# A change to a kernel

A Trainium2 kernel in Tile. Each change is traced through the code before it is run; then its result is given, and at the end why.

## The inputs

From the reference program:

~~~python
D_MODEL = 1024
BATCH = 1
SEQ = 256
DEPTH = 2
HEAD_DIM = 64
Q_BLOCK = 128
MIX_W = 256
N_BRANCH = 4
SB_HEADS = 4
NSA_HEADS = 4
NSA_GATES = 3
CMP_LEN = 32
CMP_STRIDE = 16
SEL_LEN = 64
SEL_TOPK = 16
WINDOW = 512
RET_HEADS = 4
RET_CHUNK = 128
GLA_HEADS = 4
GLA_DK = 32
GLA_DV = 64
GLA_LOWRANK = 16
GLA_TAU = 16.0
GLA_CHUNK = 64
PEER_HEADS = 8
N_KEYS = 128
N_EXPERTS = N_KEYS * N_KEYS
PEER_TOPK = 16
PEER_QDIM = 256
PEER_BLOCK = 128
DN_ALPHA = (2 * DEPTH) ** 0.25
DN_BETA = (8 * DEPTH) ** -0.25
LN_EPS = 1e-5
NEG = -1e30
IN_WIDTHS = (
    MIX_W, MIX_W, MIX_W,
    NSA_HEADS * HEAD_DIM,
    HEAD_DIM, HEAD_DIM, HEAD_DIM, HEAD_DIM, HEAD_DIM, HEAD_DIM,
    NSA_HEADS * NSA_GATES,
    MIX_W, MIX_W, MIX_W, MIX_W,
    GLA_HEADS * GLA_DK, GLA_HEADS * GLA_DK,
    GLA_HEADS * GLA_DV, GLA_HEADS * GLA_DV,
    GLA_LOWRANK,
    N_BRANCH * D_MODEL,
)
IN_TOTAL = sum(IN_WIDTHS)
kernel_name = 'hybrid_sb_nsa_ret_gla_peer_deepnorm'
def setup_inputs(seed: int = 0) -> dict:
    key = jax.random.key(seed)
    ks = jax.random.split(key, 24)
    f32 = jnp.float32
    L = DEPTH
    def nrm(k, shape, scale):
        return jax.random.normal(k, shape, f32) * scale
    return {
        'x': nrm(ks[0], (BATCH, SEQ, D_MODEL), 1.0),
        'ln_in_g': 1.0 + nrm(ks[1], (D_MODEL,), 0.02),
        'ln_in_b': nrm(ks[2], (D_MODEL,), 0.02),
        'w_in': nrm(ks[3], (L, D_MODEL, IN_TOTAL), D_MODEL ** -0.5),
        'nsa_cmp_pos': nrm(ks[4], (L, CMP_LEN, HEAD_DIM), 0.1),
        'nsa_cmp_wk': nrm(ks[5], (L, CMP_LEN * HEAD_DIM, HEAD_DIM), (CMP_LEN * HEAD_DIM) ** -0.5),
        'nsa_cmp_wv': nrm(ks[6], (L, CMP_LEN * HEAD_DIM, HEAD_DIM), (CMP_LEN * HEAD_DIM) ** -0.5),
        'ret_gn_g': 1.0 + nrm(ks[7], (L, MIX_W), 0.02),
        'ret_gn_b': nrm(ks[8], (L, MIX_W), 0.02),
        'gla_w_alpha': nrm(ks[9], (L, GLA_LOWRANK, GLA_HEADS * GLA_DK), GLA_LOWRANK ** -0.5),
        'gla_b_alpha': nrm(ks[10], (L, GLA_HEADS * GLA_DK), 0.1),
        'gla_norm_g': 1.0 + nrm(ks[11], (L, GLA_HEADS * GLA_DV), 0.02),
        'w_branch': nrm(ks[12], (L, N_BRANCH, MIX_W, D_MODEL), DN_BETA * MIX_W ** -0.5),
        'w_out': nrm(ks[13], (L, D_MODEL, D_MODEL), DN_BETA * D_MODEL ** -0.5),
        'ln1_g': 1.0 + nrm(ks[14], (L, D_MODEL), 0.02),
        'ln1_b': nrm(ks[15], (L, D_MODEL), 0.02),
        'peer_wq': nrm(ks[16], (L, D_MODEL, PEER_HEADS * PEER_QDIM), D_MODEL ** -0.5),
        'peer_keys': nrm(ks[17], (L, PEER_HEADS, 2, N_KEYS, PEER_QDIM // 2), (PEER_QDIM // 2) ** -0.5),
        'peer_u': nrm(ks[18], (L, N_EXPERTS, D_MODEL), D_MODEL ** -0.5),
        'peer_v': nrm(ks[19], (L, N_EXPERTS, D_MODEL), DN_BETA * PEER_HEADS ** -0.5),
        'ln2_g': 1.0 + nrm(ks[20], (L, D_MODEL), 0.02),
        'ln2_b': nrm(ks[21], (L, D_MODEL), 0.02),
    }
def setup_inputs(seed=0):
    import zlib
    import numpy as np
    out = dict(_drawn_inputs(seed))
    spreads = {}
    factors = {'nsa_cmp_pos': 5.289,
     'ret_gn_g': 25.381,
     'ret_gn_b': 25.373,
     'gla_w_alpha': 4.853,
     'gla_b_alpha': 8.0,
     'gla_norm_g': 24.595,
     'nsa_cmp_wk': 3.246}
    for name, (base, spread) in spreads.items():
        noise = np.random.default_rng([zlib.crc32(name.encode()), seed]).standard_normal(out[name].shape)
        drawn = base * np.exp(spread * noise) if base else spread * noise
        out[name] = jnp.asarray(drawn.astype(out[name].dtype))
    for name, factor in factors.items():
        out[name] = (out[name] * factor).astype(out[name].dtype)
    return out
~~~

## The kernel

This version passes the check below. Parts that the changes do not touch are left out, as marked.

~~~python
import math
from contextlib import ExitStack, nullcontext
import numpy as np
import concourse.bass as bass
import concourse.tile as tile
from concourse import mybir
from concourse._compat import with_exitstack
F32 = mybir.dt.float32
F32R = mybir.dt.float32r
BF16 = mybir.dt.bfloat16
I32 = mybir.dt.int32
U32 = mybir.dt.uint32
# ... lines 13 to 16 left out
P = 128
S = 256
D = 1024
ND = D // P
DEPTH = 2
ALPHA = (2 * DEPTH) ** 0.25
EPS = 1e-5
NEG = -1e30
NB = 128
RUNS = [16, 8, 5, 4, 3, 2, 2, 2] + [1] * 8
# ... lines 27 to 36 stand in the diff
    COFF[_n] = (_o, _w)
    _o += _w
CWID = _o
def make_consts():
    c = np.zeros((P, CWID), np.float64)
    def put(name, a):
        o, w = COFF[name]
# ... lines 44 to 63 stand in the diff
        m = 1 << j
        ref = (t_ // (2 * m)) * 2 * m + m - 1
        upper = (t_ // m) % 2 == 1
        glat[:, j] = np.where(upper, (s_ > ref) & (s_ <= t_), (s_ > t_) & (s_ <= ref)) / 16.0
# ... lines 68 to 84 stand in the diff
    for h in range(4):
        for k in range(15):
            sel[k, h * 32 + k] = 1.0
    put("sel", sel)
    put("ones", np.ones((P, 128)))
    masks = np.zeros((P, 7, 64), np.int32)
    for j in range(7):
        m = 1 << j
        full = ((s_ // (2 * m)) == (t_ // (2 * m))) & ((s_ // m) % 2 == 0)
        masks[:, j] = full[:, (i // m) % 2 == 1]
    iota = np.tile(np.arange(128, dtype=np.float32), (P, 1))
    small = np.concatenate([np.eye(P, dtype=np.float32), iota], axis=1)
    return c.astype(np.float32), masks.reshape(P, 7 * 64), small
def lay_out(x, ln_in_g, ln_in_b, w_in, nsa_cmp_pos, nsa_cmp_wk, nsa_cmp_wv, ret_gn_g, ret_gn_b,
            gla_w_alpha, gla_b_alpha, gla_norm_g, w_branch, w_out, ln1_g, ln1_b,
            peer_wq, peer_keys, peer_u, peer_v, ln2_g, ln2_b):
    A = lambda v: np.ascontiguousarray(np.asarray(v))
    w_in = A(w_in)
    L = w_in.shape[0]
# ... lines 104 to 106 left out
    cols += r(256, 256) + r(0, 256)
    cols += r(1024, 64) + r(1088, 64) + r(1152, 64) + r(1280, 64)
    cols += r(768, 256) + r(1676, 256) + r(1420, 256) + r(2188, 256) + r(2956, 256)
    assert len(cols) == N_T * P
    cols += r(3228, 4096)
    wt = w_in[:, :, cols].reshape(L, ND, P, N_T + 32, P).transpose(0, 3, 2, 1, 4)
    c1 = r(512, 256) + r(1932, 256)
    c2 = r(2700, 256) + r(1216, 64) + r(1344, 64) + r(1408, 12) + r(3212, 16)
    wn1 = w_in[:, :, c1].reshape(L, 4, 2, P, 512).transpose(0, 1, 3, 2, 4)
# ... lines 116 to 122 stand in the diff
    wq = A(peer_wq).reshape(L, ND, P, 16, P).transpose(0, 3, 2, 1, 4)
    keys = A(peer_keys).transpose(0, 4, 1, 2, 3).reshape(L, P, 16, P)
    u = A(peer_u).reshape(L, NB, P, ND, P).transpose(0, 1, 4, 3, 2)
    v = A(peer_v).reshape(L, NB, P, D)
    consts, masks, small = make_consts()
    d = dict(
        x=A(x).reshape(S, D), ln_in_g=A(ln_in_g), ln_in_b=A(ln_in_b), wt=wt, wn1=wn1, wn2=wn2, pos=pos, wk=wk, wv=wv,
        chan=chan, walpha=A(gla_w_alpha), balpha=A(gla_b_alpha).reshape(L, 1, P),
        wbr=A(w_branch).reshape(L, 4, 2, P, D), wout=A(w_out).reshape(L, ND, P, D),
        ln1_g=A(ln1_g), ln1_b=A(ln1_b), wq=wq, keys=keys, u=u, v=v, ln2_g=A(ln2_g), ln2_b=A(ln2_b),
        consts=consts, masks=masks, small=small,
    )
    return {k: np.ascontiguousarray(a) for k, a in d.items()}
@with_exitstack
def trunk(ctx: ExitStack, tc: tile.TileContext, a: dict, out: bass.AP):
    nc = tc.nc
    L = a["wt"].shape[0]
    mm = nc.tensor.matmul
    act = nc.scalar.activation
    tt = nc.vector.tensor_tensor
    ts = nc.vector.tensor_scalar
    stt = nc.vector.scalar_tensor_tensor
    root = ctx.enter_context(tc.tile_pool(name="root", bufs=1))
    stream = ctx.enter_context(tc.tile_pool(name="stream", bufs=3))
# ... lines 147 to 149 left out
    tiny = ctx.enter_context(tc.tile_pool(name="tiny", bufs=2))
    small = root.tile([P, 256], F32, name="small")
    nc.sync.dma_start(small, a["small"])
    identr = small[:, 0:128]
# ... lines 154 to 159 left out
    xh = root.tile([P, ND, S], F32R, name="xh")
    xl = root.tile([P, ND, S], F32R, name="xl")
    def bank(name):
        return psr.tile([P, 512], F32, tag="rot", name=name)
    def abank(name):
        return psa.tile([P, 512], F32, tag="att", name=name)
    def two(name):
        return psb[0].tile([P, 2, 512], F32, tag="two", name=name)
    def split(raw, hi, lo, pool=False):
        act(hi, raw, AF.Copy)
        if pool:
            nc.gpsimd.tensor_tensor(lo, raw, hi.bitcast(F32), op=ALU.subtract)
        else:
            last_lo[0] = tt(lo, raw, hi.bitcast(F32), op=ALU.subtract)
    last_lo, last_mm, ln_end = [None], [None], [None]
    def unit(src, shape=(P, D), pool=False, where=None):
        raw = stream.tile(list(shape), F32, tag="raw", name="raw")
        nc.sync.dma_start(raw, src)
        hi = (where or stream).tile(list(shape), F32R, tag="hi", name="hi")
        lo = (where or stream).tile(list(shape), F32R, tag="lo", name="lo")
        split(raw, hi, lo, pool)
        return hi, lo
    def three(o, ah, al, bh, bl, start, stop):
# ... lines 183 to 190 stand in the diff
        v = tiny.tile(shape, F32, tag=tag + "v", name=tag + "v")
        nc.gpsimd.tensor_scalar(v, var, EPS, None, op0=ALU.add)
        nc.gpsimd.tensor_tensor(v, v, mhalf[:, :shape[1]], op=ALU.pow)
        return v
    def layer_norm(get, g_src, b_src, pool, last=None):
        g = pool.tile([P, D], F32, tag="lng", name="lng", bufs=1)
        b = pool.tile([P, D], F32, tag="lnb", name="lnb", bufs=1)
        for t_, s_ in ((g, g_src), (b, b_src)):
            nc.sync.dma_start(t_, bass.AP(tensor=s_.tensor, offset=s_.offset, ap=[[0, P], [1, D]]))
        def block(tb):
# ... lines 201 to 208 left out
            for k in range(2):
                c = slice(k * 512, k * 512 + 512)
# ... lines 211 to 231 left out
    def natural(y, parts, first, last, tbs=(0, 1)):
        for tb, half in ((0, None), (1, 0), (1, 1)):
            if tb not in tbs:
                continue
            sl = slice(tb * P, (tb + 1) * P)
            for n, (ah, al, hi, lo) in enumerate(parts):
                for h in ((0, 1) if half is None else (half,)):
                    hs = slice(h * 512, h * 512 + 512)
                    o = y[tb][h]
                    mm(o, ah[:, sl], hi[:, hs], start=first and n == 0, stop=False)
                    mm(o, ah[:, sl], lo[:, hs], start=False, stop=False)
                    mm(o, al[:, sl], hi[:, hs], start=False, stop=last and n == len(parts) - 1)
    def accumulators(es, name):
        py = es.enter_context(tc.tile_pool(name=name, bufs=1, space=PSUM, reuse_waits="tile"))
        return [[py.tile([P, 512], F32, name=f"y{tb}{h}") for h in range(2)] for tb in range(2)]
    def mixing(l):
        with ExitStack() as es:
            mg = es.enter_context(tc.tile_pool(name=f"mg{l}", bufs=1, side="right"))
            mix = mg.tile([P, ND, S], F32, name="mix")
            eb = es.enter_context(ExitStack())
# ... lines 252 to 257 stand in the diff
                    tblock(a["wt"][l, b0 + j], o[:, j * S:(j + 1) * S])
                act(dst, o[:, :n * S].rearrange("p (j t) -> p j t", j=n) if n > 1 else o[:, :S], func, scale=scale)
            def new(name, n=2):
                return at.tile([P, n, S] if n > 1 else [P, S], F32, name=name)
            v1 = at.tile([P, 2, 512], F32, name="v1")
            v2 = at.tile([P, 2, 412], F32, name="v2")
            def nchunk(src, dst, w, guard=False):
                o2 = two("o_n")
                for ks_ in ((0, 1), (2, 3)):
                    us = []
                    for k2 in ks_:
                        with tc.issue_after(ln_end[0].ins) if guard and k2 else nullcontext():
                            us.append(unit(src[l, k2], (P, 2, w)))
                    for tb in range(2):
                        sl = slice(tb * P, (tb + 1) * P)
                        o = o2[:, tb, :w]
                        for k2, (hi, lo) in zip(ks_, us):
                            for j in range(2):
                                k = 2 * k2 + j
                                mm(o, xh[:, k, sl], hi[:, j, :], start=k == 0, stop=False)
# ... lines 278 to 293 stand in the diff
                return t_
            oT = {}
            def out_split(n, src):
                hi = at.tile([P, 2, S], F32R, tag="oh", name="oh", bufs=2)
                lo = at.tile([P, 2, S], F32R, tag="ol", name="ol", bufs=2)
                split(src, hi, lo)
                oT[n] = (hi, lo)
            gates = {}
            def gate_blocks(n):
                g = at.tile([P, ND, S], F32, tag="gates", name="gates", bufs=2)
                for j in range(4):
                    o = bank("o_m")
                    for i in range(2):
                        tblock(a["wt"][l, N_T + 8 * n + 2 * j + i], o[:, i * S:(i + 1) * S])
                    act(g[:, 2 * j:2 * j + 2, :], o.rearrange("p (j t) -> p j t", j=2), AF.Copy)
# ... lines 309 to 315 stand in the diff
                    o = bank("o_p")
                    for i in range(2):
                        d = 2 * dp + i
                        for c in range(2):
                            hi, lo = us[c]
                            three(o[:, i * S:(i + 1) * S], hi[:, d * P:(d + 1) * P], lo[:, d * P:(d + 1) * P],
                                  oh[:, c, :], ol[:, c, :], c == 0, c == 1)
                    ov = o.rearrange("p (j t) -> p j t", j=2)
                    g_ = gates[n][:, 2 * dp:2 * dp + 2, :]
                    m_ = mix[:, 2 * dp:2 * dp + 2, :]
                    if not first:
                        tt(m_, ov, g_, op=ALU.mult)
                    else:
                        tt(g_, ov, g_, op=ALU.mult)
                        (nc.gpsimd.tensor_tensor if n != 2 else tt)(m_, m_, g_, op=ALU.add)
                first.append(n)
            def stick_breaking():
                ob = abank("ob")
                obv = ob.rearrange("p (j t) -> p j t", j=2)
                for hb in range(2):
                    z = two("z")
                    for par in range(2):
                        rows = slice(64 * par, 64 * par + 64)
                        mm(z[:, par, 0:256], sbk[rows, hb, 0:128], sbq[rows, hb, :], start=True, stop=True)
                        mm(z[:, par, 256:384], sbk[rows, hb, 128:256], sbq[rows, hb, 128:256], start=False, stop=True, skip_group_check=True)
                    zv = z[:, :, 0:384]
                    e = tmp.tile([P, 2, 384], F32, tag="sbe", name="sbe")
                    act(e, zv, AF.Abs)
                    act(e, e, AF.Exp, scale=-1.0)
                    act(e, e, AF.Ln, bias=onec)
                    sp = tmp.tile([P, 2, 384], F32, tag="sbsp", name="sbsp")
                    stt(sp, zv, 0.0, e, op0=ALU.max, op1=ALU.add)
                    for q in (0, 256):
                        tt(sp[:, :, q:q + P], sp[:, :, q:q + P], C("sbmask")[:, None, :].to_broadcast([P, 2, P]), op=ALU.mult)
                    for par in range(2):
                        mm(z[:, par, 0:256], C("negtri"), sp[:, par, 0:256], start=False, stop=False, skip_group_check=True)
# ... lines 352 to 359 stand in the diff
                        vv = lambda sb: v1[:, sb, h * 64:(h + 1) * 64]
                        mm(obv[rows, hb, :], vv(0), w[:, par, 0:256], start=True, stop=False)
                        mm(obv[rows, hb, 128:256], vv(1), w[:, par, 256:384], start=False, stop=True)
                out_split(0, obv)
            def nsa():
                blk = []
                for src, nm in ((kc0, "bk"), (vc0, "bv")):
                    b_ = at.tile([P, 16, 15], F32, name=nm)
                    sv = src.rearrange("p (b i j) -> p b i j", b=16, i=8)
                    for j in range(2):
                        rows = slice(64 * j, 64 * j + 64)
                        for i1 in range(2):
                            tt(b_[rows, 8 * i1:8 * i1 + 8, :].rearrange("p i c -> p c i"),
                               sv[rows, i1:i1 + 15, :, j],
                               pos[rows, None, 8 * i1:8 * i1 + 8].to_broadcast([64, 15, 8]), op=ALU.add)
# ... lines 375 to 383 stand in the diff
                vc = at.tile([15, 64], F32, name="vc")
                act(vc, cv[:15, :64], AF.Copy)
                cr = abank("cr")
                mm(cr[:, :64], C("sel")[:15, :], vc, start=True, stop=True)
                vbd = at.tile([P, 2, P], F32, name="vbd")
                nc.vector.memset(vbd, 0.0)
                for h in range(4):
                    act(vbd[32 * h:32 * h + 32, h // 2, (h % 2) * 64:(h % 2) * 64 + 64], cr[32 * h:32 * h + 32, :64], AF.Copy)
                ce = two("ce")
                E, O = ce[:, 0, :], ce[:, 1, :]
                pc = at.tile([P, 2, 4, 32], F32, name="pc")
                nc.vector.memset(pc, 0.0)
                for tb in range(2):
                    for h in range(4):
                        base, hb = (h % 2) * 64, h // 2
                        rows = slice(base, base + 64)
                        bk = (E, O)[h % 2]
                        c0 = (tb * 2 + hb) * 16
                        mm(bk[:, c0:c0 + 15], nq[rows, hb, tb * P:(tb + 1) * P], kcT[rows, :], start=True, stop=True)
                cb = C("cmpb").rearrange("p (b h c) -> p b h c", b=2, h=4)
                for par, bk in enumerate((E, O)):
                    tt(pc[:, :, par::2, 0:15], bk[:, 0:64].rearrange("p (b h c) -> p b h c", b=2, h=2)[:, :, :, 0:15],
                       cb[:, :, par::2, :], op=ALU.add)
                pcv = pc.rearrange("p b h c -> p (b h) c")
                mx = tiny.tile([P, 8], F32, tag="cmx", name="cmx")
                nc.vector.tensor_reduce(mx, pcv[:, :, 0:15], axis=AX.X, op=ALU.max)
                tt(pcv[:, :, 0:15], pcv[:, :, 0:15], mx[:, :, None].to_broadcast([P, 8, 15]), op=ALU.subtract)
                act(pcv[:, :, 0:15], pcv[:, :, 0:15], AF.Exp)
                sm = tiny.tile([P, 8], F32, tag="csm", name="csm")
                nc.vector.tensor_reduce(sm, pcv[:, :, 0:15], axis=AX.X, op=ALU.add)
                nc.vector.reciprocal(sm, sm)
                smv = sm.rearrange("p (b h) -> p b h", b=2)
                tt(smv, smv, ng[:, :, 0::3], op=ALU.mult)
                tt(smv, smv, C("anyc")[:, :, None].to_broadcast([P, 2, 4]), op=ALU.mult)
                tt(pcv[:, :, 0:15], pcv[:, :, 0:15], sm[:, :, None].to_broadcast([P, 8, 15]), op=ALU.mult)
                pt = abank("cpt")
                for tb in range(2):
                    nc.tensor.transpose(pt[:, tb * P:(tb + 1) * P], pc[:, tb].rearrange("p h c -> p (h c)"), ident)
                pcT = at.tile([P, S], F32, name="pcT")
                act(pcT, pt[:, :S], AF.Copy)
                ob = abank("nob")
# ... lines 425 to 431 stand in the diff
                        w_ = (tb + 1) * P
                        sc = tmp.tile([P, 4, w_], F32, tag=f"w{2 * tb + 2}", name="nsc")
                        bk = two("nse")
                        bv_ = bk.rearrange("p r (j s) -> p r j s", j=2)
                        for par in range(2):
# ... lines 437 to 449 stand in the diff
                        for sb in range(tb + 1):
                            bk = abank("npt")
                            for h in range(4):
                                nc.tensor.transpose(bk[:, h * P:(h + 1) * P], sc[:, h, sb * P:(sb + 1) * P], ident)
                            act(pT[:, sb, :, tb * P:(tb + 1) * P], bk.rearrange("p (h t) -> p h t", h=4), AF.Copy)
                    for par in range(2):
                        vv = lambda sb: v2[:, sb, 256 + 64 * br:320 + 64 * br]
                        mm(obv[par * 64:par * 64 + 64, :, :], vv(0), pT[:, 0, par::2, :], start=False, stop=False, skip_group_check=True)
                        mm(obv[par * 64:par * 64 + 64, :, 128:256], vv(1), pT[:, 1, par::2, 128:256], start=False, stop=br == 1, skip_group_check=True)
                out_split(1, obv)
            def finish(n, og, sil_t, gi, bi):
                pt = abank("fpt")
                for tb in range(2):
                    for c in range(2):
                        nc.tensor.transpose(pt[:, (c * 2 + tb) * P:(c * 2 + tb + 1) * P], og[:, tb, c * P:(c + 1) * P], ident)
                y = tmp.tile([P, 2, S], F32, tag="fy", name="fy")
                ptv = pt.rearrange("p (c t) -> p c t", c=2)
                for c in range(2):
                    if bi is not None:
                        ts(y[:, c], ptv[:, c], chan[:, gi, c:c + 1], chan[:, bi, c:c + 1], op0=ALU.mult, op1=ALU.add)
                    else:
                        ts(y[:, c], ptv[:, c], chan[:, gi, c:c + 1], None, op0=ALU.mult)
                tt(y, y, sil_t, op=ALU.mult)
                out_split(n, y)
            def retention():
                dc = C("ret").rearrange("p (h t) -> p h t", h=4)
                o = abank("ro")
                ov = o.rearrange("p (b h d) -> p b h d", b=2, h=4)
                for hb in range(2):
                    z = two("rz")
                    for par in range(2):
                        rows = slice(64 * par, 64 * par + 64)
# ... lines 482 to 488 stand in the diff
                        mm(ov[:, 0, h, :], w[:, par, 0:128], vv(0), start=True, stop=True)
                        mm(ov[:, 1, h, :], w[:, par, 128:256], vv(0), start=True, stop=False)
                        mm(ov[:, 1, h, :], w[:, par, 256:384], vv(1), start=False, stop=True)
                og = tmp.tile([P, 2, 4, 64], F32, tag="og", name="og")
                act(og, ov, AF.Copy)
                ogv = og.rearrange("p b h d -> p (b h) d")
                st = tiny.tile([P, 8, 6], F32, tag="rst", name="rst")
                mv = tiny.tile([P, 8, 2], F32, tag="rmv", name="rmv")
# ... lines 497 to 500 left out
                tt(ogv, ogv, mv[:, :, 0:1].to_broadcast([P, 8, 64]), op=ALU.subtract)
                tt(ogv, ogv, rs[:, :, None].to_broadcast([P, 8, 64]), op=ALU.mult)
                return lambda: finish(2, og.rearrange("p b h d -> p b (h d)"), silr, 0, 1)
            def gla():
                x0 = abank("ga")
                for tb in range(2):
                    sl = slice(tb * P, (tb + 1) * P)
                    mm(x0[:, sl], lrT[:, sl], wal, start=True, stop=False)
                    mm(x0[:, sl], C("ones")[:1, :], bal, start=False, stop=True)
# ... lines 510 to 517 left out
                for tb in range(2):
                    sl = slice(tb * P, (tb + 1) * P)
# ... lines 520 to 547 left out
                for hp in range(2):
                    hs = (2 * hp, 2 * hp + 1)
                    for tb in range(2):
                        sl = slice(tb * P, (tb + 1) * P)
# ... lines 552 to 566 left out
                    for tb in range(2):
                        place(big, 64 * tb, tb, hs, 6)
                    act(atto[:, 2 * hp:2 * hp + 2, :], big[:, :, P:2 * P], AF.Copy)
                o = abank("go")
                ov = o.rearrange("p (b h d) -> p b h d", b=2, h=4)
                for h in range(4):
                    vv = lambda sb: v2[:, sb, h * 64:(h + 1) * 64]
                    mm(ov[:, 0, h, :], atts[0][:, h, :], vv(0), start=True, stop=True)
                    mm(ov[:, 1, h, :], atts[1][:, h, :], vv(1), start=True, stop=False)
                    mm(ov[:, 1, h, :], atto[:, h, :], vv(0), start=False, stop=True)
                sq = tmp.tile([P, 8, 64], F32, tag="w2", name="gsq")
                act(sq, o.rearrange("p (g d) -> p g d", g=8), AF.Square)
                ms = tiny.tile([P, 8], F32, tag="gms", name="gms")
                nc.vector.tensor_reduce(ms, sq, axis=AX.X, op=ALU.add)
                ts(ms, ms, 1.0 / 64, None, op0=ALU.mult)
                rs = rsqrt_eps(ms, [P, 8], "gn")
                og = tmp.tile([P, 2, 4, 64], F32, tag="og", name="og2")
                tt(og.rearrange("p b h d -> p (b h) d"), o.rearrange("p (g d) -> p g d", g=8),
                   rs[:, :, None].to_broadcast([P, 8, 64]), op=ALU.mult)
                return lambda: finish(3, og.rearrange("p b h d -> p b (h d)"), silg, 2, None)
# ... lines 587 to 626 stand in the diff
            for nm, src, r0 in (("kc0", kv, 0), ("vc0", kv, 64), ("ks", kk, 0), ("kw", kk, 64)):
                t_ = new(nm, 1)
                for q in (0, 64):
                    nc.sync.dma_start(t_[q:q + 64, :], src[r0:r0 + 64, :])
                halves[nm] = t_
# ... lines 632 to 642 stand in the diff
                merge(m)
            merge(2)
            eb.close()
            mg2 = es.enter_context(tc.tile_pool(name=f"mg2{l}", bufs=1, reuse_waits="tile"))
            mh = mg2.tile([P, ND, S], F32R, name="mh")
            ml = mg2.tile([P, ND, S], F32R, name="ml")
# ... lines 649 to 657 stand in the diff
                ln(tb)
    def experts(l, last):
        with ExitStack() as es:
            ep = es.enter_context(tc.tile_pool(name=f"ep{l}", bufs=1, reuse_waits="tile"))
            eb = es.enter_context(ExitStack())
            bp0 = eb.enter_context(tc.tile_pool(name=f"bp{l}", bufs=1, side="right", reuse_waits="tile"))
            B0 = bp0.tile([P, NB // 2, S], F32, name="B0")
            i1T = ep.tile([P, S], BF16, name="i1T")
            i2T = ep.tile([P, S], BF16, name="i2T")
            gT = ep.tile([P, 3, S], BF16, name="gT")
            Q = NB // 4
            def expert_act(e2, B, pool):
                o = bank("o_u")
                for i in range(2):
                    tblock(a["u"][l, 2 * e2 + i], o[:, i * S:(i + 1) * S], pool and i == 1)
                j = e2 % Q
                act(B[:, 2 * j:2 * j + 2, :], o.rearrange("p (j t) -> p j t", j=2), AF.Gelu)
            with ExitStack() as es2:
                kp = es2.enter_context(tc.tile_pool(name=f"kp{l}", bufs=1, reuse_waits="tile"))
# ... lines 677 to 679 left out
                def advance(budget):
                    with tc.issue_after(last_lo[0].ins):
# ... lines 682 to 685 left out
                def top16(v_, i_, s_, n, tag):
                    def first():
                        nc.vector.max(v_[:, 0:8], s_)
                        nc.vector.max_index(i_[:, 0:8], v_[:, 0:8], s_)
                    def second():
                        s2 = kp.tile([P, n], F32, tag=tag, name=tag, bufs=2)
                        nc.vector.match_replace(s2, v_[:, 0:8], s_, -3e38)
                        nc.vector.max(v_[:, 8:16], s2)
                        nc.vector.max_index(i_[:, 8:16], v_[:, 8:16], s2)
                    return [(0.4 if n > 64 else 0.25, first), (0.6 if n > 64 else 0.35, second)]
                for g in range(4):
                    kt = kp.tile([P, 4, P], F32, tag="kt", name="kt", bufs=2)
                    nc.sync.dma_start(kt, a["keys"][l, :, 4 * g:4 * g + 4, :])
                    sb_ = [abank("s0"), abank("s1")]
                    for jp in range(2):
# ... lines 701 to 714 stand in the diff
                        for j in range(4):
                            h, p_ = (4 * g + j) // 2, j % 2
                            steps += top16(tv[:, tb, h, p_, :], ti[:, tb, h, p_, :], sc[:, j, :], P, "s2")
                tf = kp.tile([P, 2, 8, 2, 16], F32, name="tf")
                tfv = tf.rearrange("p b h s k -> p (b h) s k")
                tvv = tv.rearrange("p b h s k -> p (b h) s k")
                df = kp.tile([P, 16, 2, 16], F32, name="df")
                cv = kp.tile([P, 16, NCAND], F32, name="cv")
                bv = kp.tile([P, 16, 16], F32, name="bv")
                bp = kp.tile([P, 16, 16], U32, name="bp")
                mx = kp.tile([P, 16], F32, name="mx")
                full = lambda n: kp.tile([P, 16, 16], F32, name=n)
                pos, rank, f1, f2 = full("bpf"), full("rank"), full("f1"), full("f2")
                def prep():
                    nc.vector.tensor_copy(tf, ti)
                    tt(df[:, :, :, 1:16], tfv[:, :, :, 1:16], tfv[:, :, :, 0:15], op=ALU.subtract)
                def cand(dst, src, o, a0, na, nb_):
                    return lambda: tt(dst[:, :, o:o + na * nb_].rearrange("p g (i j) -> p g i j", i=na),
                                      src[:, :, 0, a0:a0 + na, None].to_broadcast([P, 16, na, nb_]),
                                      src[:, :, 1, None, 0:nb_].to_broadcast([P, 16, na, nb_]), op=ALU.add)
# ... lines 735 to 789 left out
                e2 = 0
# ... lines 791 to 799 left out
            ep2 = es.enter_context(tc.tile_pool(name=f"ep2{l}", bufs=1, reuse_waits="tile"))
# ... lines 801 to 847 left out
            vq = es.enter_context(tc.tile_pool(name=f"vq{l}", bufs=4, side="right", reuse_waits="tile"))
# ... lines 849 to 855 left out
        for tb in range(2):
            nc.sync.dma_start(xin[:, tb, :], a["x"][tb * P:(tb + 1) * P, :])
        ln0 = layer_norm(lambda tb, k: xin[:, tb, k * 512:(k + 1) * 512], a["ln_in_g"], a["ln_in_b"], p0)
        for tb in range(2):
# ... lines 860 to 876 left out
~~~

## The check

Each version is built for the chip and then run in the instruction-level simulator with its race detector on. The run must end, and the outputs must be finite and agree with the reference within bounds. A version can fail by a data race, a semaphore race, a deadlock, NaN or inf, wrong values, a read of memory that it has not written, or a refusal by the build. The simulator fills memory that was never written with NaN and refuses most reads of bytes that still belong to an earlier tile. Tile gives a tile its slot at its first write; tiles of one tag take their slots in the order in which the code first writes them, while other ready work may be reordered; a deadlock over slots is found when the kernel is built.

## Change 1, to the kernel above

~~~diff
--- before.py
+++ after.py
@@ -27,10 +27,13 @@
 NCAND = sum(RUNS)
 N_T = 18
 _parts = [
-    ("ident", 128), ("sbmask", 128), ("sbbias", 384), ("negtri", 128), ("negones", 128),
-    ("ret", 4 * 384), ("glat", 9 * 128), ("nsab", 4 * 256), ("cmpb", 2 * 4 * 15), ("anyc", 2),
-    ("sel", 128), ("ones", 128),
+    ("glat", 9 * 128), ("ones", 128),
+    ("sbmask", 128), ("sbbias", 128), ("negtri", 128), ("negones", 128),
+    ("nd", 256), ("cmpb", 2 * 4 * 15), ("anyc", 2), ("sel", 128),
+    ("ret", 4 * 256),
 ]
+GROUPS = {"a": ("glat", "ones"), "b": ("sbmask", "sbbias", "negtri", "negones"),
+          "c": ("nd", "cmpb", "anyc", "sel"), "d": ("ret",)}
 COFF = {}
 _o = 0
 for _n, _w in _parts:
@@ -44,20 +47,17 @@
         c[: a.shape[0], o:o + w] = a.reshape(a.shape[0], w)
     i = np.arange(P)
     s_, t_ = i[:, None], i[None, :]
-    put("ident", np.eye(P))
     strict = (s_ < t_).astype(np.float64)
     put("sbmask", strict)
-    b = np.where(strict > 0, 0.0, NEG)
-    put("sbbias", np.concatenate([b, np.zeros((P, P)), b], axis=1))
+    put("sbbias", np.where(strict > 0, 0.0, NEG))
     put("negtri", -(s_ >= t_).astype(np.float64))
     put("negones", -np.ones((P, P)))
-    ret = np.zeros((P, 4, 384))
+    ret = np.zeros((P, 4, 256))
     for h in range(4):
         lg = math.log1p(-(2.0 ** (-5.0 - h)))
         dg = np.where(t_ >= s_, np.exp(lg * np.maximum(t_ - s_, 0)), 0.0) * 0.125
         ret[:, h, :128] = dg
-        ret[:, h, 128:256] = np.exp(lg * (t_ + 128 - s_)) * 0.125
-        ret[:, h, 256:] = dg
+        ret[:, h, 128:] = np.exp(lg * (t_ + 128 - s_)) * 0.125
     put("ret", ret)
     glat = np.zeros((P, 9, P))
     for j in range(7):
@@ -68,17 +68,14 @@
     glat[:, 7] = (s_ > t_) / 16.0
     glat[:, 8] = (s_ <= t_) / 16.0
     put("glat", glat)
-    nsab = np.zeros((P, 4, 256))
     cmpb = np.zeros((P, 2, 4, 15))
     for h in range(4):
         sl = 2.0 ** (-8.0 * (h + 1) / 4)
-        t = i[:, None] + 128
-        s = np.arange(256)[None, :]
-        nsab[:, h] = np.where(s <= t, -sl * (t - s), NEG)
         for tb in range(2):
             dc = (i[:, None] + 128 * tb) - (np.arange(15)[None, :] * 16 + 31)
             cmpb[:, tb, h] = np.where(dc >= 0, -sl * dc, NEG)
-    put("nsab", nsab)
+    ts_ = np.arange(256)[None, :] - (i[:, None] + 128)
+    put("nd", np.where(ts_ <= 0, ts_, 1e2 * NEG))
     put("cmpb", cmpb)
     put("anyc", np.stack([(i >= 31), np.ones(P)], axis=1).astype(np.float64))
     sel = np.zeros((15, 128))
@@ -116,7 +113,6 @@
     wn2 = w_in[:, :, c2].reshape(L, 4, 2, P, 412).transpose(0, 1, 3, 2, 4)
     pos = A(nsa_cmp_pos).reshape(L, 16, 2, 64).transpose(0, 2, 3, 1).reshape(L, P, 16)
     wk = A(nsa_cmp_wk).reshape(L, 16, P, 64).transpose(0, 2, 1, 3)
-    wk = np.concatenate([wk, wk], axis=3)
     wv = A(nsa_cmp_wv).reshape(L, 16, P, 64).transpose(0, 2, 1, 3)
     chan = np.stack([A(ret_gn_g).reshape(L, 2, P), A(ret_gn_b).reshape(L, 2, P),
                      A(gla_norm_g).reshape(L, 2, P)], axis=1).transpose(0, 3, 1, 2)
@@ -183,8 +179,13 @@
         mm(o, ah, bh, start=start, stop=False)
         mm(o, ah, bl, start=False, stop=False)
         return mm(o, al, bh, start=False, stop=stop)
-    def tblock(src, o, pool=False):
+    def tblock(src, o, pool=False, fresh=False):
         hi, lo = unit(src, (P, ND, P), pool)
+        if fresh:
+            for n, (w, x_) in enumerate(((hi, xh), (lo, xh), (hi, xl))):
+                for k in range(ND):
+                    last_mm[0] = mm(o, w[:, k, :], x_[:, k, :], start=n == 0 and k == 0, stop=n == 2 and k == ND - 1)
+            return
         for k in range(ND):
             last_mm[0] = three(o, hi[:, k, :], lo[:, k, :], xh[:, k, :], xl[:, k, :], k == 0, k == ND - 1)
     def rsqrt_eps(var, shape, tag):
@@ -252,6 +253,8 @@
             psb[0] = eb.enter_context(tc.tile_pool(name=f"psb{l}", bufs=2, space=PSUM, reuse_waits="tile"))
             at = eb.enter_context(tc.tile_pool(name=f"at{l}", bufs=1, reuse_waits="tile"))
             tmp = eb.enter_context(tc.tile_pool(name=f"tmp{l}", bufs=1, reuse_waits="tile"))
+            last_exp = [None]
+            tc.keep_in_program_order(nc.scalar.preload_act_table_set("natural_log_exp_and_others"))
             def proj_pair(b0, n, dst, scale=1.0, func=AF.Copy):
                 o = bank("o_t")
                 for j in range(n):
@@ -278,16 +281,11 @@
                                 mm(o, xh[:, k, sl], lo[:, j, :], start=False, stop=False)
                                 mm(o, xl[:, k, sl], hi[:, j, :], start=False, stop=k == ND - 1)
                 act(dst, o2[:, :, :w], AF.Copy)
-            def silu_pair(b0, nm):
-                o = bank("o_g")
-                for j in range(2):
-                    tblock(a["wt"][l, b0 + j], o[:, j * S:(j + 1) * S])
+            def silu(raw):
                 sg = tmp.tile([P, 2, S], F32, tag="sg", name="sg")
-                ov = o.rearrange("p (j t) -> p j t", j=2)
-                act(sg, ov, AF.Sigmoid)
-                t_ = new(nm)
-                tt(t_, ov, sg, op=ALU.mult)
-                return t_
+                with tc.issue_after(last_exp[0].ins):
+                    act(sg, raw, AF.Sigmoid)
+                nc.gpsimd.tensor_tensor(raw, raw, sg, op=ALU.mult)
             def proj(b0, n, nm, scale=1.0):
                 t_ = new(nm, n)
                 proj_pair(b0, n, t_, scale)
@@ -309,7 +307,8 @@
                 gates[n] = g
             first = []
             def merge(n):
-                act(gates[n], gates[n], AF.Sigmoid)
+                with tc.issue_after(last_exp[0].ins):
+                    act(gates[n], gates[n], AF.Sigmoid)
                 us = [unit(a["wbr"][l, n, c]) for c in range(2)]
                 oh, ol = oT[n]
                 for dp in range(4):
@@ -352,8 +351,11 @@
                         mm(z[:, par, 128:256], C("negones"), sp[:, par, 256:384], start=False, stop=False, skip_group_check=True)
                         mm(z[:, par, 256:384], C("negtri"), sp[:, par, 256:384], start=False, stop=True, skip_group_check=True)
                     w = e
-                    tt(w, zv, C("sbbias")[:, None, :].to_broadcast([P, 2, 384]), op=ALU.add)
-                    act(w, w, AF.Exp)
+                    for q in (0, 256):
+                        tt(w[:, :, q:q + P], z[:, :, q:q + P], C("sbbias")[:, None, :].to_broadcast([P, 2, P]), op=ALU.add)
+                    act(w[:, :, P:2 * P], z[:, :, P:2 * P], AF.Exp)
+                    wd = w.rearrange("p r (j t) -> p r j t", j=3)[:, :, 0::2, :]
+                    act(wd, wd, AF.Exp)
                     for par in range(2):
                         rows = slice(64 * par, 64 * par + 64)
                         h = 2 * hb + par
@@ -375,9 +377,10 @@
                     blk.append(b_)
                 ck = abank("ck")
                 for i in range(16):
-                    mm(ck[:, :15], wk[:, i, :], blk[0][:, i, :], start=i == 0, stop=i == 15)
+                    mm(ck[:64, :15], wk[:, i, :], blk[0][:, i, :], start=i == 0, stop=i == 15)
                 kcT = at.tile([P, 15], F32, name="kcT")
-                act(kcT, ck[:, :15], AF.Copy)
+                act(kcT[:64, :], ck[:64, :15], AF.Copy)
+                nc.sync.dma_start(kcT[64:, :], kcT[:64, :])
                 cv = abank("cv")
                 for i in range(16):
                     mm(cv[:15, :64], blk[1][:, i, :], wv[:, i, :], start=i == 0, stop=i == 15)
@@ -425,7 +428,7 @@
                 obv = ob.rearrange("p (j t) -> p j t", j=2)
                 for hb in range(2):
                     mm(obv[:, hb, :], vbd[:, hb, :], pcT, start=hb == 0, stop=False, skip_group_check=True)
-                nb = C("nsab").rearrange("p (h s) -> p h s", h=4)
+                nd = C("nd")
                 for br, kT in enumerate((ks, kw)):
                     pT = tmp.tile([P, 2, 4, S], F32, tag="w8", name="npT")
                     for tb in range(2):
@@ -437,13 +440,13 @@
                             rows = slice(par * 64, par * 64 + 64)
                             for hb in range(2):
                                 mm(bv_[:, par, hb, 0:w_], nq[rows, hb, tb * P:(tb + 1) * P], kT[rows, 0:w_], start=True, stop=True)
-                        for par in range(2):
-                            tt(sc[:, par::2, :], bv_[:, par, :, 0:w_], nb[:, par::2, 256 - w_:], op=ALU.add)
+                        for h in range(4):
+                            stt(sc[:, h, :], nd[:, 256 - w_:], 2.0 ** (-2.0 * (h + 1)), bv_[:, h % 2, h // 2, 0:w_], op0=ALU.mult, op1=ALU.add)
                         mx = tiny.tile([P, 4], F32, tag="nmx", name="nmx")
                         nc.vector.tensor_reduce(mx, sc, axis=AX.X, op=ALU.max, negate=True)
                         sm = tiny.tile([P, 4], F32, tag="nsm", name="nsm")
                         for h in range(4):
-                            act(sc[:, h, :], sc[:, h, :], AF.Exp, bias=mx[:, h:h + 1], accum_out=sm[:, h:h + 1])
+                            last_exp[0] = act(sc[:, h, :], sc[:, h, :], AF.Exp, bias=mx[:, h:h + 1], accum_out=sm[:, h:h + 1])
                         nc.vector.reciprocal(sm, sm)
                         tt(sm, sm, ng[:, tb, br + 1::3], op=ALU.mult)
                         tt(sc, sc, sm[:, :, None].to_broadcast([P, 4, w_]), op=ALU.mult)
@@ -482,7 +485,9 @@
                         mm(z[:, par, 0:256], rk[rows, hb, 0:128], rq[rows, hb, :], start=True, stop=True)
                         mm(z[:, par, 256:384], rk[rows, hb, 128:256], rq[rows, hb, 128:256], start=True, stop=True)
                     w = tmp.tile([P, 2, 384], F32, tag="sbe", name="rw")
-                    tt(w, z[:, :, 0:384], dc[:, 2 * hb:2 * hb + 2, :], op=ALU.mult)
+                    hs = slice(2 * hb, 2 * hb + 2)
+                    tt(w[:, :, 0:256], z[:, :, 0:256], dc[:, hs, :], op=ALU.mult)
+                    tt(w[:, :, 256:384], z[:, :, 256:384], dc[:, hs, 0:128], op=ALU.mult)
                     for par in range(2):
                         h = 2 * hb + par
                         vv = lambda sb: v1[:, sb, 256 + h * 64:256 + (h + 1) * 64]
@@ -587,40 +592,48 @@
             nchunk(a["wn2"], v2, 412, True)
             gk = proj(0, 1, "gk")
             gq = proj(1, 1, "gq", 32 ** -0.5)
-            cs = at.tile([P, CWID], F32, name="cs")
-            nc.sync.dma_start(cs, a["consts"])
+            cst = {}
+            def load_consts(k):
+                o = COFF[GROUPS[k][0]][0]
+                w = sum(COFF[n][1] for n in GROUPS[k])
+                t_ = at.tile([P, w], F32, name="cs" + k)
+                nc.sync.dma_start(t_, a["consts"][:, o:o + w])
+                for n in GROUPS[k]:
+                    cst[n] = t_[:, COFF[n][0] - o:COFF[n][0] - o + COFF[n][1]]
+            C = lambda n: cst[n]
+            ident = identr
+            load_consts("a")
+            wal = at.tile([16, P], F32, name="wal")
+            nc.sync.dma_start(wal, a["walpha"][l])
+            bal = at.tile([1, P], F32, name="bal")
+            nc.sync.dma_start(bal, a["balpha"][l])
             masks = at.tile([P, 7, 64], I32, name="masks")
             nc.sync.dma_start(masks, a["masks"].rearrange("p (j t) -> p j t", j=7))
-            C = lambda n: cs[:, COFF[n][0]:COFF[n][0] + COFF[n][1]]
-            ident = C("ident")
-            wk = tmp.tile([P, 16, P], F32, tag="w8", name="wk")
+            chan = at.tile([P, 3, 2], F32, name="chan")
+            nc.sync.dma_start(chan, a["chan"][l])
+            lrT = at.tile([16, S], F32, name="lrT")
+            pl = abank("pl")
+            for tb in range(2):
+                nc.tensor.transpose(pl[:16, tb * P:(tb + 1) * P], v2[:, tb, 396:412], identr)
+            act(lrT, pl[:16, :S], AF.Copy)
+            ng = at.tile([P, 2, 12], F32, name="ng")
+            act(ng, v2[:, :, 384:396], AF.Exp, scale=-1.0)
+            ts(ng, ng, 1.0, None, op0=ALU.add)
+            nc.vector.reciprocal(ng, ng)
+            end = gla()
+            sbk = proj(2, 2, "sbk")
+            sbq = proj(4, 2, "sbq", 0.125)
+            load_consts("b")
+            nchunk(a["wn1"], v1, 512)
+            stick_breaking()
+            end_gla = end
+            load_consts("c")
+            wk = tmp.tile([P, 16, 64], F32, tag="w8", name="wk")
             nc.sync.dma_start(wk, a["wk"][l])
             wv = at.tile([P, 16, 64], F32, name="wv")
             nc.sync.dma_start(wv, a["wv"][l])
             pos = at.tile([P, 16], F32, name="pos")
             nc.sync.dma_start(pos, a["pos"][l])
-            chan = at.tile([P, 3, 2], F32, name="chan")
-            nc.sync.dma_start(chan, a["chan"][l])
-            wal = at.tile([16, P], F32, name="wal")
-            nc.sync.dma_start(wal, a["walpha"][l])
-            bal = at.tile([1, P], F32, name="bal")
-            nc.sync.dma_start(bal, a["balpha"][l])
-            lrT = at.tile([16, S], F32, name="lrT")
-            pl = abank("pl")
-            for tb in range(2):
-                nc.tensor.transpose(pl[:16, tb * P:(tb + 1) * P], v2[:, tb, 396:412], identr)
-            act(lrT, pl[:16, :S], AF.Copy)
-            silg = silu_pair(16, "gr")
-            silr = silu_pair(14, "rg")
-            ng = at.tile([P, 2, 12], F32, name="ng")
-            act(ng, v2[:, :, 384:396], AF.Sigmoid)
-            end = gla()
-            sbk = proj(2, 2, "sbk")
-            sbq = proj(4, 2, "sbq", 0.125)
-            with tc.issue_after(last_mm[0].ins):
-                end()
-            nchunk(a["wn1"], v1, 512)
-            stick_breaking()
             kv = proj(6, 1, "kv")
             kk = proj(7, 1, "kk")
             halves = {}
@@ -632,11 +645,17 @@
             kc0, vc0, ks, kw = (halves[n] for n in ("kc0", "vc0", "ks", "kw"))
             nq = proj(8, 2, "nq", 0.125)
             nsa()
+            load_consts("d")
             rk = proj(10, 2, "rk")
             rq = proj(12, 2, "rq")
+            silg = proj(16, 2, "gr")
+            silr = proj(14, 2, "rg")
             end = retention()
+            silu(silg)
+            silu(silr)
             gate_blocks(3)
             with tc.issue_after(last_mm[0].ins):
+                end_gla()
                 end()
             for n, m in ((0, 3), (1, 0), (2, 1)):
                 gate_blocks(n)
@@ -649,9 +668,9 @@
             for k in range(4):
                 split(mix[:, 2 * k:2 * k + 2, :], mh[:, 2 * k:2 * k + 2, :], ml[:, 2 * k:2 * k + 2, :])
             y = accumulators(es, f"pyo{l}")
-            wo = es.enter_context(tc.tile_pool(name=f"wo{l}", bufs=ND - 3, reuse_waits="tile"))
+            wo = es.enter_context(tc.tile_pool(name=f"wo{l}", bufs=ND - 1, reuse_waits="tile"))
             ln = layer_norm(residual(y), a["ln1_g"][l], a["ln1_b"][l], mg2)
-            us = [unit(a["wout"][l, k], where=None if k < 3 else wo) for k in range(ND)]
+            us = [unit(a["wout"][l, k], where=None if k < 1 else wo) for k in range(ND)]
             parts = [(mh[:, k, :], ml[:, k, :], *us[k]) for k in range(ND)]
             for tb in range(2):
                 natural(y, parts, True, True, (tb,))
@@ -701,14 +720,16 @@
                         o = bank("o_q")
                         for i in range(2):
                             with tc.issue_after(ln_end[0].ins) if g == 0 and (jp or i) else nullcontext():
-                                tblock(a["wq"][l, 4 * g + 2 * jp + i], o[:, i * S:(i + 1) * S], i == 1 and g > 0)
+                                tblock(a["wq"][l, 4 * g + 2 * jp + i], o[:, i * S:(i + 1) * S], i == 1 and g > 0, g + jp + i == 0)
                             advance(1.3)
                         q = kp.tile([P, 2, S], F32, tag="q", name="q", bufs=2)
                         act(q, o.rearrange("p (j t) -> p j t", j=2), AF.Copy)
-                        for i in range(2):
-                            j = 2 * jp + i
+                        if jp == 0:
+                            q0 = q
+                    with tc.issue_after(last_mm[0].ins):
+                        for j in range(4):
                             for tb in range(2):
-                                mm(sb_[tb][:, j * P:(j + 1) * P], q[:, i, tb * P:(tb + 1) * P], kt[:, j, :], start=True, stop=True)
+                                mm(sb_[tb][:, j * P:(j + 1) * P], (q0, q)[j // 2][:, j % 2, tb * P:(tb + 1) * P], kt[:, j, :], start=True, stop=True)
                     for tb in range(2):
                         sc = kp.tile([P, 4, P], F32, tag="sc", name="sc", bufs=8)
                         act(sc, sb_[tb].rearrange("p (j n) -> p j n", j=4), AF.Copy)
~~~

### Trace

1. The hunks, in diff order.
 - Constants: reordered and grouped; `sbbias` is 128 wide, `ret` 4*256, `nd` replaces `nsab`, and `ident` is dropped.
 - `wk` is no longer doubled.
 - `tblock` gains `fresh`.
 - `mixing` gains `last_exp` and a table preload.
 - `silu_pair` becomes `silu(raw)` with the product on GpSimd.
 - `merge` puts its sigmoid behind `last_exp`.
 - `stick_breaking` biases two of three blocks.
 - `nsa` computes `kcT` on 64 rows and copies the rest by DMA; its scores use `stt`.
 - `retention` multiplies in two pieces.
 - The body of `mixing` is reordered: `end()` of GLA moves from before `stick_breaking()` to after `retention()`.
 - `wo` gets 7 buffers.
 - The experts' key matmuls move to the end of each group.

2. Do the constant groups address the right columns? `_parts` lists glat, ones; sbmask, sbbias, negtri, negones; nd, cmpb, anyc, sel; ret. Each group is contiguous in that order, so `a["consts"][:, o:o + w]` matches `COFF[n][0] - o`. Group a holds 1152+128 = 1280 columns. The sum 1280+512+506+1024 = 3322 is below the former 4986. `load_consts("b")` precedes `stick_breaking()`, "c" precedes `nsa()`, and "d" precedes `retention()`. The left-out GLA lines may name other constants; the printed ones need only `ones`.

3. Is the new bias arithmetic the same? The slope `2.0 ** (-2.0 * (h + 1))` equals `2.0 ** (-8.0 * (h + 1) / 4)`. Masked entries are -1e32, times 2^-8 about -3.9e29: finite, and exp gives 0. `bv_[:, h % 2, h // 2]` agrees with `sc[:, par::2, :]`. The `stt` has `nd` in SBUF and one PSUM input, inside the limit of one PSUM tensor input that the Trainium skill gives in "PSUM — Partial Sum Buffer".

4. Does `w` in `stick_breaking` have every column written? Columns 0:128 and 256:384 are written by `tt`, and 128:256 by Exp straight from z, where the old bias was zero. `wd` takes `0::2` of three blocks, so blocks 0 and 2. All 384 are covered. In `retention`, `dc[:, hs, 0:128]` is the same `dg` that the removed third block held.

5. Is `kcT[64:, :]` written before it is read? `act` writes rows 0 to 63 and the DMA writes 64 to 127; both precede the `mm` with `kcT[rows, :]`, and Tile tracks them. The `ng` path computes 1/(1+exp(-x)), which is the sigmoid.

6. `silg` and `silr` are read by lambdas, which look the names up when called. `silu(silg)` and `silu(silr)` come before `end_gla()` and `end()`. The GpSimd product touches only SBUF. Those names are safe.

7. Does moving `end_gla()` past `retention()` clash on tag "og" in `tmp` (bufs=1)? GLA's `og2` holds the slot until the transposes of `finish(3)`. Retention's `act(og, ov, AF.Copy)` must wait for them. Those transposes wait for `last_mm` of `gate_blocks(3)`, which needs nothing from retention's `og`. Other ready work may be reordered, so this wait alone can be met, given a free "att" bank beside `ro`.

8. What order do the tiles of tag "oh" (bufs=2) now take? `out_split` allocates `hi` with `tag="oh", bufs=2` and `lo` with `tag="ol", bufs=2`. Formerly the calls came as 3 (GLA end), 0, 1, 2. Now `stick_breaking()` calls `out_split(0, obv)`, `nsa()` calls `out_split(1, obv)`, then `end_gla()` calls it for 3 and `end()` for 2. The order is 0, 1, 3, 2.

9. In what order are they released? `oT[n]` is read only by `merge(n)`. The loop `for n, m in ((0, 3), (1, 0), (2, 1))` with `merge(m)`, then `merge(2)`, gives 3, 0, 1, 2, unchanged. Before: 3 and 0 took the two slots, 1 waited for merge(3), and 2 waited for merge(0). Now 0 and 1 take both slots, so 3 can first be written only after merge(0) or merge(1) has read its pair.

10. Can merge(0) run ahead of merge(3), since other work may be reordered? merge(0)'s matmuls write `o = bank("o_p")`, tag "rot", and tiles of one tag are first written in code order. merge(3)'s four "o_p" banks come earlier, and their matmuls read `oT[3]`, which has no slot. So merge(0)'s banks cannot be written first. This closes the cycle: split 3 → slot of `oT[0]` → matmuls of merge(0) → rot banks after merge(3) → `oT[3]`.

11. Is there another way round? The "gates" tag has bufs=2, holding `gates[3]` and `gates[0]`. `gate_blocks(1)`, which precedes merge(0), must write `gates[1]` after `gates[3]` is released by merge(3). The stream tag "hi" (bufs=3) also has two slots held by merge(3)'s `us`, and merge(0) needs two at once in code order. merge(1) is later still. No schedule escapes.

12. Remaining places. `wo` with ND - 1 = 7 buffers serves k = 1 to 7, which is seven units. `fresh` sums the same 24 products, starting at the first and stopping at the last. Tag "q" has bufs=2 and holds `q0` and `q` together, both released by the group's own matmuls; no cycle appears there. The size of the "att" pool is in left-out lines and does not affect step 10.

13. Weighing: values and reads trace as sound, and the "og" wait alone can be met. The "oh"/"ol" order 0, 1, 3, 2 against merges 3, 0, 1, 2 with two slots is a cycle on every schedule. The build should find a slot deadlock in the first layer's `mixing`, before anything is simulated.

Verdict before the run: it deadlocks (chance of passing: 4 in 100).

### Result

The version deadlocked.

~~~text
DeadlockException: Deadlock detected!
Tile oh_1714 (needed by I-1716, InstActivation from kernel.py::165) is waiting for a slot of tag 'oh' (without tag= or offset=, a tile's tag is its name) of pool 'at0' (bufs=2); all of that tag's slots are held by oh_1138, oh_771.
Tile fy_1723 (needed by I-1724, InstTensorScalarPtr from kernel.py::472) is waiting for a slot of tag 'fy' (without tag= or offset=, a tile's tag is its name) of pool 'tmp0' (bufs=1); all of that tag's slots are held by fy_1710.
Tile hi_2083 (needed by I-2085, InstActivation from kernel.py::165) is waiting for a slot of tag 'hi' (without tag= or offset=, a tile's tag is its name) of pool 'stream' (bufs=3); all of that tag's slots are held by hi_1983, hi_1989, hi_2053.
Tile raw_2175 (needed by I-2176, InstDMACopy from kernel.py::173) is waiting for a slot of tag 'raw' (without tag= or offset=, a tile's tag is its name) of pool 'stream' (bufs=3); all of that tag's slots are held by raw_2081, raw_2113, raw_2143.
If the tiles on a line above must be live at the same time, raise bufs= for their tag or give some of them another tag.
  line 894, in kernel: with tile.TileContext(nc) as tc:
~~~

## Trying a fix

Steps 8 to 10 found it: `oh_1714` is branch 3's `hi`, and `oh_771` and `oh_1138` are those of branches 0 and 1. `fy_1723` waits behind `fy_1710`; the `stream` waits follow. Merging in split order 0, 1, 3, 2 removes the cycle without an extra slot.

~~~diff
--- before.py
+++ after.py
@@ -654,9 +654,9 @@
             silu(silg)
             silu(silr)
-            gate_blocks(3)
+            gate_blocks(0)
             with tc.issue_after(last_mm[0].ins):
                 end_gla()
                 end()
-            for n, m in ((0, 3), (1, 0), (2, 1)):
+            for n, m in ((1, 0), (3, 1), (2, 3)):
                 gate_blocks(n)
                 merge(m)
~~~

Merge(0) frees a pair for split 3 and merge(1) one for split 2; the two `gates` slots follow the same order. Space stays equal, and only the order of the branch sum changes. The message reached `fy_1723`, so the "og" wait was met. What remains is a second fault hidden behind the build stop, such as a race in the reordered body. Chance of passing: 85 in 100.

The patched version passed the check.

The pass confirms that merges in split order remove the slot cycle in both layers; the patched version was not run on a chip. The patch cures the fault and keeps every part of the change, giving up only the old order of the merges and of the gate blocks. "only the order of the branch sum changes" is false: `gate_blocks` also runs 0, 1, 3, 2, and `gate_blocks(0)` now precedes the two ends. A third slot for "oh" and "ol" in `out_split` is another place to mend, untested.

## Why change 1 failed

The rule comes from the statement of the check and the message: tiles of one tag are first written in code order, and a slot is freed only when its earlier tile's readers are done. Before the change the splits and the merges both ran 3, 0, 1, 2, so two slots were enough: each late split waited for a merge that needed nothing later.

On a chip. The build stops while the instructions are being ordered, so no program exists and nothing reaches a chip.

The trace in hindsight. The verdict before the run was right. Steps 8 to 10 decided it, and they hold.

The recounts agree: 1280+512+506+1024 = 3322 against the former 4986 columns, 24 products for `fresh`, and seven `wo` units.

Step 7's wait on "og" was met in the failing build, since that build got as far as the tile `fy` of retention's end; its "att" bank rested on a left-out pool line. The use of constants in the left-out GLA lines (step 2) is settled by the patched version, which keeps the rest of the change. Step 12's experts code was not shown to be sound by the failed build, but the patched version keeps it and passes.

To carry over. When a change moves a producer among others that share a tag, write down the new order of first writes beside the order in which the tiles are last read, and compare both with `bufs`. The reads that free the slot a tile takes must not themselves wait for that tile, whether directly or through another tag whose tiles are first written in code order.
